# A change to a kernel

A Trainium2 kernel in Tile. Each change is traced through the code before it is run; then its result is given, and at the end why.

## The inputs

From the reference program:

~~~python
D_MODEL = 1024
BATCH = 1
SEQ = 512
DEPTH = 2
GRID_W = 64
CTX_LEN = 256
N_MIXERS = 4
EPS = 1e-6
F32 = jnp.float32
ML_HEADS = 4
ML_DK = 256
ML_DV = 512
ML_QK = ML_HEADS * ML_DK
ML_INNER = ML_HEADS * ML_DV
ML_CHUNK = 64
ML_SPLITS = (ML_QK, 2 * ML_QK, 2 * ML_QK + ML_INNER, 2 * ML_QK + 2 * ML_INNER, 2 * ML_QK + 3 * ML_INNER)
ML_PROJ = 2 * ML_QK + 3 * ML_INNER + 4 * ML_HEADS
AT_HEADS = 16
AT_KV_HEADS = 4
AT_GROUP = AT_HEADS // AT_KV_HEADS
AT_HEAD_DIM = 64
AT_WINDOW = 128
AT_BLOCK = 128
AT_Q = AT_HEADS * AT_HEAD_DIM
AT_KV = AT_KV_HEADS * AT_HEAD_DIM
AT_SPLITS = (AT_Q, AT_Q + AT_KV, AT_Q + 2 * AT_KV)
AT_PROJ = 2 * AT_Q + 2 * AT_KV
ROPE_BASE = 10000.0
SC_WIDTH = D_MODEL
SC_KSIZE = 3
SC_PROJ = 4 * SC_WIDTH
HG_EXPAND = 128
HG_HEADS = D_MODEL // HG_EXPAND
HG_FDIM = HG_HEADS * HG_EXPAND
HG_IDIM = D_MODEL
HG_HEAD_I = HG_IDIM // HG_HEADS
HG_CHUNK = 64
HG_SPLITS = (HG_FDIM, 2 * HG_FDIM, 3 * HG_FDIM, 3 * HG_FDIM + HG_IDIM)
def setup_inputs(seed: int = 0) -> dict:
    key = jax.random.key(seed)
    ks = iter(jax.random.split(key, 40))
    def nrm(shape, scale):
        return scale * jax.random.normal(next(ks), shape, F32)
    n_a, n_b, n_c, n_d = (_layers_of(m) for m in range(N_MIXERS))
    d = D_MODEL
    f_bias = jnp.linspace(3.0, 6.0, ML_HEADS, dtype=F32)
    ml_gate_b = jnp.stack([nrm((n_a, ML_HEADS), 0.1), f_bias + nrm((n_a, ML_HEADS), 0.1),
                           nrm((n_a, ML_HEADS), 0.1), f_bias + nrm((n_a, ML_HEADS), 0.1)], axis=1)
    return {
        'x': nrm((BATCH, SEQ, d), 1.0),
        'c': nrm((BATCH, d), 1.0),
        'ctx': nrm((BATCH, CTX_LEN, d), 1.0),
        'c_ctx': nrm((d,), 1.0),
        'ada_w': nrm((DEPTH, d, 3 * d), 0.5 * d ** -0.5),
        'ada_b': nrm((DEPTH, 3 * d), 0.02),
        'norm_g': 1.0 + nrm((DEPTH, d), 0.02),
        'ml_w_in': nrm((n_a, d, ML_PROJ), d ** -0.5),
        'ml_gate_b': ml_gate_b,
        'ml_head_g': 1.0 + nrm((n_a, ML_INNER), 0.02),
        'ml_w_out': nrm((n_a, ML_INNER, d), ML_INNER ** -0.5),
        'at_w_in': nrm((n_b, d, AT_PROJ), d ** -0.5),
        'at_q_g': 1.0 + nrm((n_b, AT_HEAD_DIM), 0.02),
        'at_k_g': 1.0 + nrm((n_b, AT_HEAD_DIM), 0.02),
        'at_sink': nrm((n_b, AT_HEADS), 1.0),
        'at_w_out': nrm((n_b, AT_Q, d), AT_Q ** -0.5),
        'sc_w_in': nrm((n_c, d, SC_PROJ), d ** -0.5),
        'sc_conv_w': nrm((n_c, SC_KSIZE, SC_WIDTH), SC_KSIZE ** -0.5),
        'sc_conv_b': nrm((n_c, SC_WIDTH), 0.02),
        'sc_w_out': nrm((n_c, SC_WIDTH, d), SC_WIDTH ** -0.5),
        'hg_w_in': nrm((n_d, d, HG_PROJ), d ** -0.5),
        'hg_f_b': nrm((n_d, 2, HG_FDIM), 0.1),
        'hg_lb': nrm((n_d, 2, DEPTH, HG_FDIM), 0.1),
        'hg_head_g': 1.0 + nrm((n_d, HG_IDIM), 0.02),
        'hg_w_out': nrm((n_d, HG_IDIM, d), HG_IDIM ** -0.5),
    }
def setup_inputs(seed=0):
    import zlib
    import numpy as np
    out = dict(_drawn_inputs(seed))
    spreads = {}
    factors = {'ada_b': 3.611,
     'norm_g': 8.0,
     'ml_head_g': 8.0,
     'at_q_g': 8.0,
     'at_k_g': 8.0,
     'at_sink': 8.0}
    for name, (base, spread) in spreads.items():
        noise = np.random.default_rng([zlib.crc32(name.encode()), seed]).standard_normal(out[name].shape)
        drawn = base * np.exp(spread * noise) if base else spread * noise
        out[name] = __import__('jax').numpy.asarray(drawn.astype(out[name].dtype))
    for name, factor in factors.items():
        out[name] = (out[name] * factor).astype(out[name].dtype)
    return out
~~~

## The kernel

This version passes the check below. Parts that the changes do not touch are left out, as marked.

~~~python
from contextlib import ExitStack
import concourse.bass as bass
import concourse.tile as tile
from concourse import mybir
from concourse.masks import make_identity
from concourse._compat import with_exitstack
F32 = mybir.dt.float32
F32R = mybir.dt.float32r
BF16 = mybir.dt.bfloat16
I32 = mybir.dt.int32
AF = mybir.ActivationFunctionType
ALU = mybir.AluOpType
AX = mybir.AxisListType
P = 128
D = 1024
KT = D // P
TL = 512
TC = 256
T = TL + TC
EPS = 1e-6
NH0 = 4
MAGIC = 196608.0
CLAMP = 30.0
NEG = -30000.0
BIG = -(2.0**100)
WARM, WARM2 = 36, 8
HEAD0 = "ooodommommommommodd"
MODS = (None, (3, 3, 2, 2), (3, 3, 2, 2), (4, 0, 0, 0))
ACTN = 2
PLAN = (
    ("q", 1, 0, 4),
    ("z", 1, 1, 5),
    ("q", 2, 7, 11),
    ("z", 2, 12, 16),
    ("q", 3, 15, 19),
    ("z", 3, 24, 24),
    ("w", 0, 10, 10),
    ("w", 1, 18, 23),
    ("w", 2, 28, 31),
    ("w", 3, 31, 31),
)
LO, LZ = ((1, 1), (0, 0)), ((0, 0), (1, 1))
LQ = ((1, 0), (1, 1), (0, 1), (0, 0))
LG = ((1, 0), (0, 1), (1, 0), (1, 0))
LW = ((1, 1), (1, 1), (1, 0), (1, 1))
RS0 = 1.34 * 2.0**62
PASSES = ((0, 0), (0, 1), (1, 0))
@with_exitstack
def hybrid_kernel(ctx: ExitStack, tc: tile.TileContext, a: dict, out: bass.AP, dbg=None):
    nc = tc.nc
    ve, se, ge, te, sy = nc.vector, nc.scalar, nc.gpsimd, nc.tensor, nc.sync
    dbg = dbg or {}
    sb = ctx.enter_context(tc.tile_pool(name="sb", bufs=1))
    dr = ctx.enter_context(tc.tile_pool(name="dr", bufs=1, space=bass.MemoryType.DRAM))
    sb0 = tc.alloc_tile_pool(name="sb0", bufs=1, reuse_waits="tile")
    ps0 = tc.alloc_tile_pool(name="ps0", bufs=1, space=bass.MemoryType.PSUM, reuse_waits="tile")
    cnt = [0]
    def mk(pool, shape, dt, tag, bufs=1, name=None):
        cnt[0] += 1
        return pool.tile(shape, dt, tag=tag, bufs=bufs, name=f"{name or tag}{cnt[0]}")
    def t_(shape, dt, tag, bufs=1):
        return mk(sb, shape, dt, tag, bufs)
    def t0(shape, dt, tag, bufs=1):
        return mk(sb0, shape, dt, tag, bufs)
    def big(name):
        return mk(ps0, [P, 1024], F32, "big", 3, name)
    def ch(name):
        return mk(ps0, [P, 1024], F32, "ch", 1, name)
    def tmp(n=T, dt=F32):
        return t0([P, n], dt, "tmp", 5)
    def f32(ap):
        return ap.bitcast(F32)
    def copy(eng, dst, src):
        if eng is se:
            se.copy(dst, src)
        else:
            eng.tensor_copy(dst, src)
    def split(src, hi, lo, he=None, le=None):
        copy(he or se, hi, src)
        return (le or ve).tensor_sub(lo, src, f32(hi))
    def tri(dst, src, d, nb):
        sgn = 1 - 2 * d
        ge.affine_select(out=dst, in_=src, pattern=[[0, nb], [sgn, P]], compare_op=ALU.is_ge,
                         fill=NEG, base=0, channel_multiplier=-sgn)
    vga, vgb = t0([P, 3072], F32, "vga"), t0([P, 3072], F32, "vgb")
    qkp = t0([P, 6144], F32, "qkp")
    stage = [v[:, 1024 * i : 1024 * i + 1024] for v, n in ((vga, 3), (vgb, 3), (qkp, 6)) for i in range(n)]
    stage.append(t0([P, 1024], F32, "qkt"))
    csil = t0([P, 2, KT], F32, "csil")
    ccol = t0([P, KT, 32], F32, "ccol")
    adab = t_([P, 2, 3, KT], F32, "adab")
    ng = t_([P, 2, KT], F32, "ng")
    hg = t_([P, 16], F32, "hg")
    gb = t_([P, 1], F32, "gb")
    small = [(csil, a["cct"]), (adab, a["adab"]), (ng, a["ng"]), (hg, a["hg"]), (gb, a["gb"])]
    def load_x(small=()):
        xs = [t_([P, 4, T], F32, n) for n in ("xa", "xb")]
        for j in range(KT):
            sy.dma_start(xs[j // 4][:, j % 4], a["xin"][:, j])
            for dst, src in small[j : j + 1]:
                sy.dma_start(dst, src)
        return xs, [xs[j // 4][:, j % 4] for j in range(KT)]
    _, x = load_x(small)
    loaded = [0]
    def ada0(c):
        r = []
        for i in range(4):
            st = stage[loaded[0] % len(stage)]
            loaded[0] += 1
            sy.dma_start(st, a["ada0"][c, i])
            r += [st[:, 0:TL], st[:, TL : 2 * TL]]
        return r
    st0 = [ada0(0)]
    ge.memset(ccol, 0.0)
    ones = t0([P, P], F32, "ones")
    ge.memset(ones, 1.0)
    zero = tmp()[:, 0:P]
    ge.memset(zero, 0.0)
    onesr = t0([P, P], F32R, "onesr")
    ve.tensor_copy(onesr, ones)
    zeror = t0([P, P], F32R, "zeror")
    ve.tensor_copy(zeror, zero)
    ident = t_([P, P], F32, "ident")
    make_identity(nc, ident)
    sel2 = t0([P, 2], F32, "sel2")
    ve.tensor_reduce(sel2, ident.rearrange("p (g r) -> p r g", g=4)[:, 0:2], axis=AX.X, op=ALU.add)
    tiny = t0([P, 1], F32, "tiny")
    ge.memset(tiny, 1e-37)
    modc = t_([P, 2, 3, KT, 2], F32, "modc")
    bp1 = t_([P, 2, KT], F32, "bp1")
    def load_w(src, le=None, he=None, raw=None):
        if raw is None:
            raw = t_([P, 1024], F32, "wraw", 2)
        sy.dma_start(raw, src)
        hi = t_([P, 1024], F32R, "whi", 3)
        lo = t_([P, 1024], F32R, "wlo", 3)
        split(raw, hi, lo, he, le)
        return [w.rearrange("p (k c) -> p k c", k=4) for w in (hi, lo)]
    def load_unit(arr, le=(0, 0)):
        return [load_w(arr[hf], (ve, ge)[le[hf]]) for hf in range(2)]
    def after(*insts):
        st = ExitStack()
        for i in insts:
            st.enter_context(tc.issue_after(getattr(i, "ins", i)))
        return st
    def mm3(outs, w, ms, first, last):
        for i, (s, m) in enumerate(PASSES):
            for o, mv in zip(outs, ms):
                te.matmul(o, w[s], mv[m], start=first and i == 0, stop=last and i == 2)
    def rsqrt(dst, v, y, w, prev=None, tiny=0.0):
        if prev is not None:
            with after(prev):
                tbl = se.preload_act_table_set("natural_log_exp_and_others")
            with after(tbl):
                se.activation(y, v, AF.Ln, bias=tiny)
        else:
            se.activation(y, v, AF.Ln)
        exp = se.activation(y, y, AF.Exp, scale=-0.5)
        ve.tensor_mul(w, y, y)
        ve.scalar_tensor_tensor(w, w, -0.5, v, ALU.mult, ALU.mult)
        return exp, ve.scalar_tensor_tensor(dst, w, 1.5, y, ALU.add, ALU.mult)
    def dots(layer, part, j, src, c2, vecs=(0, 1)):
        for v in vecs:
            junk = t0([P, 1024], BF16, "junk", 1)
            ve.tensor_tensor_reduce(
                out=junk, in0=src, in1=c2[:, v], scale=1.0, scalar=0.0,
                op0=ALU.mult, op1=ALU.add, accum_out=modc[:, layer, part, j, v : v + 1])
    def mod_quarter(R, srcs, c):
        for kk in range(2):
            for g in range(4):
                te.matmul(R[32 * g : 32 * g + 32], ccol[:, 4 * kk + g], srcs[4 * kk + g], start=kk == 0, stop=kk == 1)
        rt = tmp()[:, 0:TL]
        se.copy(rt, R)
        for q in range(4):
            te.matmul(R[:, 2 * q : 2 * q + 2], rt[:, q * P : (q + 1) * P], sel2, start=True, stop=True)
        js = slice(2 * c, 2 * c + 2)
        p4 = R[:, 0:8].rearrange("p (r j v) -> p r j v", r=2, v=2)
        ve.tensor_add(modc[:, 0, 0, js], p4[:, 0], adab[:, 0, 0, js, None].to_broadcast([P, 2, 2]))
        m = modc[:, 0, 1, js]
        ve.tensor_add(m, p4[:, 1], bp1[:, 0, js, None].to_broadcast([P, 2, 2]))
        ve.tensor_mul(m, m, ng[:, 0, js, None].to_broadcast([P, 2, 2]))
    HL = HC = None
    def hparts(k, lat=True, cx=True):
        r = []
        if lat:
            r.append((HL[:, 0, k], HL[:, 1, k]))
        if cx:
            r.append((HC[:, 0, k], HC[:, 1, k]))
        return r
    pst = ch("pstat")
    def warm(dst, n):
        for _ in range(n):
            te.matmul(dst[:, 0:TL], zeror, zeror[:, None, :].to_broadcast([P, 4, P]), start=True, stop=True)
    warm(pst, WARM)
    lastadd = []
    for js in ((0, 1, 2, 3), (4, 5), (6, 7)):
        for j in js:
            q = tmp()
            lastsq = se.activation(q, x[j], AF.Square)
            if j == 1:
                se.activation(csil, csil, AF.Silu)
                ve.tensor_copy(ccol[:, :, 0:2], csil.rearrange("p v k -> p k v"))
            if j == js[0]:
                ss = q
            else:
                with after(*lastadd):
                    lastadd = [ve.tensor_add(ss, ss, q)]
        for l, r in ((0, TL), (TL, T)):
            laststat = te.matmul(pst[:, l:r], ones, ss[:, l:r], start=(j == 3), stop=(j == 7))
    with after(*lastadd):
        ve.tensor_scalar(bp1, adab[:, :, 1], 1.0, None, op0=ALU.add)
    rstd = t0([P, T], F32, "bc0")
    v_, y_, w_ = tmp(), tmp(), tmp()
    def rs(l, r, prev=None):
        ve.tensor_scalar(v_[:, l:r], pst[:, l:r], 1.0 / D, EPS, op0=ALU.mult, op1=ALU.add)
        return rsqrt(rstd[:, l:r], v_[:, l:r], y_[:, l:r], w_[:, l:r], prev)
    rstd_exp, _ = rs(0, TL, lastsq)
    rs(TL, T)
    R = ch("R")
    mod_quarter(R[:, 0:TL], st0[0], 0)
    HL = t_([P, 2, KT, TL], F32R, "HL")
    HC = t_([P, 2, KT, TC], F32R, "HC")
    def enter(j, v, xr, hf):
        l, r = ((0, TL), (TL, T))[v]
        se.activation(hf[:, l:r], xr[:, l:r], AF.Identity,
                      scale=modc[:, 0, 1, j, v : v + 1], bias=modc[:, 0, 0, j, v : v + 1])
        dst = (HL, HC)[v]
        split(hf[:, l:r], dst[:, 0, j], dst[:, 1, j])
    wgt = t0([P, 3072], F32R, "s")
    acc = [big("pqk") for _ in range(3)]
    pbw = t0([P, 1024], F32R, "pb")
    warm(acc[0], WARM2)
    wq = [[load_w(a["w0"][0, u, 0]), None] for u in range(2)]
    st0.append(ada0(1))
    wq[0][1] = load_w(a["w0"][0, 0, 1])
    st0.append(ada0(2))
    raw = t_([P, 1024], F32, "wraw", 2)
    sy.dma_start(raw, a["w0"][0, 1, 1])
    split(raw, wgt[:, 2048:3072], pbw)
    wq[1][1] = [w.rearrange("p (k c) -> p k c", k=4) for w in (wgt[:, 2048:3072], pbw)]
    st0.append(ada0(3))
    wg = [wgt[:, i * 1024 : (i + 1) * 1024].rearrange("p (k c) -> p k c", k=KT) for i in range(2)]
    raw = t_([P, 1024], F32, "wraw", 2)
    sy.dma_start(raw, a["wg"])
    split(raw, wgt[:, 0:1024], wgt[:, 1024:2048])
    lastmm = None
    for j in range(KT):
        if j % 2 and j < KT - 1:
            c = j // 2 + 1
            with after(lastmm):
                mod_quarter(R[:, c % 2 * TL : c % 2 * TL + TL], st0[c], c)
        xr, hf = tmp(), tmp()
        ve.tensor_mul(xr, x[j], rstd)
        enter(j, 0, xr, hf)
        enter(j, 1, xr, hf)
        st, sp = j == 0, j == KT - 1
        hl, hc = hparts(j)
        wj = [[[wq[u][j // 4][m][:, j % 4, f * P : (f + 1) * P] for m in range(2)] for f in range(2)] for u in range(2)]
        for u in range(2):
            for f in range(2):
                mm3((acc[u][:, f * TL : (f + 1) * TL],), wj[u][f], [hl], st, sp)
        if j == 0:
            for u in range(2):
                te.matmul(acc[2][:, u * TL : (u + 1) * TL], zeror, zeror[:, None, :].to_broadcast([P, 4, P]),
                          start=True, stop=False)
        for u in (1, 0):
            for f in range(2):
                for i, (wi, m) in enumerate(PASSES):
                    lastmm = te.matmul(acc[2][:, u * TL + f * TC : u * TL + (f + 1) * TC], wj[u][f][wi], hc[m],
                                       start=False, stop=sp and f == 1 and i == 2)
    pg = ch("pgate")
    for j in range(KT):
        mm3((pg[:, 0:TL], pg[:, TL:T]), (wg[0][:, j], wg[1][:, j]), hparts(j), j == 0, j == KT - 1)
    c_d = dr.tile([16, P], F32, name="c_d")
    crow = t0([16, P], F32, "crow")
    qkp = t0([P, 6144], F32R, "qkp")
    qk = qkp.rearrange("p (m f t) -> p m f t", m=4, f=2)
    def evac(u, lat):
        for f in range(2):
            src = acc[u][:, f * TL : (f + 1) * TL] if lat else acc[2][:, u * TL + f * TC : u * TL + (f + 1) * TC]
            split(src, *(qk[:, 2 * u + m, f, 0:TL] if lat else qk[:, 2 * u + m, f, TL:T] for m in range(2)))
    evac(0, True)
    evac(1, False)
    evac(0, False)
    evac(1, True)
    pt = ch("pct")[0:16, 0:P]
    te.transpose(pt, csil.rearrange("p v k -> p (v k)"), ident)
    se.copy(crow, pt)
    sy.dma_start(c_d, crow)
    negM_d = dr.tile([64, T], F32, name="negM_d")
    mexp_d = dr.tile([64, T], F32, name="mexp_d")
    gcol = t0([P, 6, 8], F32, "gcol")
    ebcol = t0([P, 6, 8], F32, "ebcol")
    def gates(pg):
        rows = t0([P, 3072], F32, "vgb")
        f, i_, t2, t3 = [rows[0:64, i * T : (i + 1) * T] for i in range(4)]
        t4, f2 = tmp()[0:64], tmp()[0:64]
        se.activation(f, pg[0:64, 0:T], AF.Identity, bias=gb[0:64])
        se.activation(i_, pg[64:128, 0:T], AF.Identity, bias=gb[64:128])
        ve.tensor_scalar(t2, f, CLAMP, 0.0, op0=ALU.add, op1=ALU.min)
        ve.tensor_scalar(f, f, -CLAMP, None, op0=ALU.max)
        se.activation(f, f, AF.Exp, scale=-1.0)
        se.activation(f, f, AF.Ln, bias=1.0)
        ve.tensor_sub(f, t2, f)
        ve.tensor_scalar(t2, f, MAGIC, MAGIC, op0=ALU.add, op1=ALU.subtract)
        ve.tensor_sub(f, f, t2)
        def scan(dst, src, op):
            for r, (c0, l0) in ((slice(0, 32), (slice(TL, T), slice(0, TL))),
                                (slice(32, 64), (slice(T - 1, TL - 1, -1), slice(TL - 1, None, -1)))):
                ve.tensor_tensor_scan(dst[r, c0], src[r, c0], src[r, c0], 0.0, op0=op, op1=ALU.bypass)
                last = dst[r, T - 1 : T] if r.start == 0 else dst[r, TL : TL + 1]
                ve.tensor_tensor_scan(dst[r, l0], src[r, l0], src[r, l0], last, op0=op, op1=ALU.bypass)
        scan(t3, t2, ALU.add)
        scan(t2, f, ALU.add)
        fa, fb = t3, t2
        ve.tensor_scalar(f, i_, MAGIC, MAGIC, op0=ALU.add, op1=ALU.subtract)
        ve.tensor_sub(i_, i_, f)
        ve.tensor_sub(f, f, fa)
        ve.tensor_sub(i_, i_, fb)
        se.activation(i_, i_, AF.Exp)
        scan(t4, f, ALU.max)
        ve.tensor_add(fa, fa, t4)
        ve.tensor_add(fa, fa, fb)
        ve.tensor_scalar(f2, fa, 0.0, MAGIC, op0=ALU.min, op1=ALU.add)
# ... lines 325 to 328 left out
        sy.dma_start(mexp_d, fa)
        for src, dst in ((f, gcol), (i_, ebcol)):
            pt = ch("pgt")
            for b in range(6):
                te.transpose(pt[:, b * 64 : (b + 1) * 64], src[:, b * P : (b + 1) * P], ident[0:64, 0:64])
            p3 = pt[:, 0:384].rearrange("p (b c) -> p b c", b=6)
            for d in range(2):
                gates.last = ve.tensor_copy(dst[:, :, 4 * d : 4 * d + 4], p3[:, :, 32 * d : 32 * d + 4])
    def proj_ft(unit, f, name):
        pb = big(name)
        for k in range(KT):
            hi, lo = unit[k // 4]
            c = slice(f * P, (f + 1) * P)
            mm3((pb[:, 0:TL], pb[:, TL:T]), (hi[:, k % 4, c], lo[:, k % 4, c]), hparts(k), k == 0, k == KT - 1)
        return pb
    def q_k(h, between):
        qkp = t0([P, 6144], F32R, "qkp")
        v = qkp.rearrange("p (m f t) -> p m f t", m=4, f=2)
        for u in range(2):
            unit = load_unit(a["w0"][h, u])
            for f in range(2):
                pb = proj_ft(unit, f, "pqk")
                if u == f == 0:
                    between()
                split(pb[:, 0:T], v[:, 2 * u, f], v[:, 2 * u + 1, f])
        return qkp, v
    def scores(v):
        s = t0([P, 3584], F32, "s")
        for b in (4, 5, 0, 1, 2, 3):
            pb = big("psc")
            ks = slice(b * P, (b + 1) * P)
            for f in range(2):
                w = (v[:, 2, f, ks], v[:, 3, f, ks])
                lat, cx = [[(v[:, 0, f, l:r], v[:, 1, f, l:r])] for l, r in ((0, TL), (TL, T))]
                if b < 4:
                    mm3((pb[:, 0:TL],), w, lat, f == 0, f == 1)
                else:
                    mm3((pb[:, 0:TL], pb[:, TL:T]), w, lat + cx, f == 0, f == 1)
            o, n = (b * TL, TL) if b < 4 else (2048 + (b - 4) * T, T)
            scores.last = se.mul(s[:, o : o + n], pb[:, 0:n], 0.0625)
        return s
    def decay(h, s, qkp):
# ... lines 371 to 374 left out
        def col(t, b, d):
            return t[:, b, 4 * d + h : 4 * d + h + 1]
        def rows(d):
            nM[d] = t0([P, T], F32, f"bc{d}")
            sy.dma_start(nM[d], negM_d[32 * d + h : 32 * d + h + 1].partition_broadcast(P))
            nD[d] = tmp()
            tri(nD[d].rearrange("p (b t) -> p b t", t=P), nM[d].rearrange("p (b t) -> p b t", t=P), d, 6)
        def ebl(d, b, *ranges):
            e = tmp()
            l, r = b * P, (b + 1) * P
            se.activation(e[:, l:r], nD[d][:, l:r], AF.Exp, bias=col(gcol, b, d))
            for lo, hi in ranges:
                se.activation(e[:, lo:hi], nM[d][:, lo:hi], AF.Exp, bias=col(gcol, b, d))
            return e
        def mul(dst, e, d, b, s_ap):
            ve.scalar_tensor_tensor(dst, e, col(ebcol, b, d), s_ap, ALU.mult, ALU.mult)
        def den_split(acc):
            hl = [tmp(T, F32R), tmp(T, F32R)]
            split(acc, hl[0], hl[1])
            return hl
        def floor(d):
            f = t0([P, T], F32, f"bc{d}")
            sy.dma_start(f, mexp_d[32 * d + h : 32 * d + h + 1].partition_broadcast(P))
            return f
        def den_mm(hl, floor, den):
            pd = ch("pden")
            for i in range(2):
                for lo, hi in ((0, TL), (TL, T)):
                    te.matmul(pd[:, lo:hi], onesr, hl[i][:, lo:hi], start=(i == 0), stop=(i == 1))
            t = tmp()
            se.activation(t, pd[:, 0:T], AF.Abs)
            ve.tensor_max(den, t, floor)
            return den
        rows(1)
        acc = tmp()
        e = ebl(1, 4, (0, TL))
        mul(B4, e[:, 0:640], 1, 4, S4[:, 0:640])
# ... lines 412 to 414 left out
        mul(B5[:, TL:640], e[:, 640:T], 1, 5, S5[:, 640:T])
        ge.tensor_add(acc[:, 0:TL], B4[:, 0:TL], B5[:, 0:TL])
        ge.tensor_add(acc[:, TL:640], B4[:, TL:640], S5[:, TL:640])
        ge.tensor_copy(acc[:, 640:T], B5[:, TL:640])
        for b in range(4):
            sj = s[:, b * TL : (b + 1) * TL]
# ... lines 421 to 423 left out
            if b:
                mul(sj[:, 0:l], e[:, 0:l], 1, b, sj[:, 0:l])
                ge.tensor_add(acc[:, 0:l], acc[:, 0:l], sj[:, 0:l])
        ge.tensor_add(acc[:, 0:TL], acc[:, 0:TL], pbt[:, 0:TL])
        hl = den_split(acc)
        fl = floor(1)
        yield
        db = den_mm(hl, fl, t0([P, T], F32, "rowt"))
        rows(0)
        acc = tmp()
        e = ebl(0, 4, (0, TL), (640, T))
        mul(S4, e, 0, 4, S4)
        e = ebl(0, 5, (0, TL))
        mul(S5[:, 0:TL], e[:, 0:TL], 0, 5, S5[:, 0:TL])
        mul(S5[:, 640:T], e[:, 640:T], 0, 5, S5[:, 640:T])
        ge.tensor_add(acc[:, 0:TL], S4[:, 0:TL], S5[:, 0:TL])
        ge.tensor_copy(acc[:, TL:640], S4[:, TL:640])
        ge.tensor_add(acc[:, 640:T], S4[:, 640:T], S5[:, 640:T])
        for b in range(4):
            sj = s[:, b * TL : (b + 1) * TL]
            l, r = b * P, (b + 1) * P
            e = ebl(0, b, *([(r, TL)] if b < 3 else []))
            mul(sj[:, l:TL], e[:, l:TL], 0, b, sj[:, l:TL])
            ge.tensor_add(acc[:, l:TL], acc[:, l:TL], sj[:, l:TL])
        hl = den_split(acc)
        fl = floor(0)
        yield
        df = den_mm(hl, fl, fl)
        ve.reciprocal(df, df)
        ve.tensor_mul(df, df, db)
        se.activation(db, db, AF.Square, scale=EPS**0.5)
# ... lines 455 to 469 left out
        for b in (4, 5, 0, 1, 2, 3):
            o, n = (b * TL, TL) if b < 4 else (2048 + (b - 4) * T, T)
            hi, lo = qkp[:, o : o + n], plo[b]
            split(s[:, o : o + n], hi, lo)
            pl[b] = (hi, lo)
        yield pl, db
    def v_proj(h, vv):
        def load(c):
            w = load_w(a["w0"][h, 2 + c // 2, c % 2])
            return [m.rearrange("p a b -> p (a b)").rearrange("p (k e) -> p k e", k=2) for m in w]
        ws = [load(0), load(1)]
        yield
        pbs = [big("pv") for _ in range(3)]
        acc = [pbs[n // 2][:, TL * (n % 2) : TL * (n % 2) + TL] for n in range(6)]
        for c in range(4):
            w = ws[c]
            for n in range(6):
                for k in (2 * c, 2 * c + 1):
                    hk = [(HL[:, m, k, n * P : (n + 1) * P] if n < 4 else HC[:, m, k, (n - 4) * P : (n - 3) * P])
                          for m in range(2)]
                    mm3((acc[n],), hk, [(w[0][:, k % 2], w[1][:, k % 2])], k == 0, k == KT - 1)
                if c == 3:
                    split(acc[n], vv[0][:, n], vv[1][:, n])
                if c == 0 and n == 1:
                    yield
            if c < 2:
                ws.append(load(c + 2))
            yield
    def pv(vv, pl, db, s):
        H = s[:, 0 : 4 * T].rearrange("p (e t) -> p e t", e=4)
        ss = tmp()
        for e in range(4):
            pb = big("ppv")
            ec = slice(e * P, (e + 1) * P)
            for n, b in enumerate((4, 5, 0, 1, 2, 3)):
                hi, lo = pl[b]
                for i, (v, m) in enumerate(((0, hi), (0, lo), (1, hi))):
                    te.matmul(pb[:, 0:TL], vv[v][:, b, ec], m[:, 0:TL], start=(n == 0 and i == 0), stop=(n == 5 and i == 2))
                    if b >= 4:
                        te.matmul(pb[:, TL:T], vv[v][:, b, ec], m[:, TL:T], start=(n == 0 and i == 0), stop=(n == 1 and i == 2))
            se.copy(H[:, e], pb[:, 0:T])
            if e == 0:
                se.activation(ss, pb[:, 0:T], AF.Square)
            else:
                sq = tmp()
                lastsq = se.activation(sq, pb[:, 0:T], AF.Square)
                (ge if e < 3 else ve).tensor_add(ss, ss, sq)
        hl = [tmp(T, F32R), tmp(T, F32R)]
        split(ss, hl[0], hl[1])
        return H, (H, hl, lastsq, db)
    def normalise(H, hl, lastsq, db):
        pb = ch("pss")
        for i in range(2):
            for lo, hi in ((0, TL), (TL, T)):
                te.matmul(pb[:, lo:hi], onesr, hl[i][:, lo:hi], start=(i == 0), stop=(i == 1))
        v = tmp()
        ve.scalar_tensor_tensor(v, pb[:, 0:T], 1.0 / 512, db, ALU.mult, ALU.add)
        r = t0([P, T], F32, "bc0")
        rsqrt(r, v, tmp(), tmp(), lastsq, tiny)
        for e in range(4):
            (ge if e % 2 else ve).tensor_mul(H[:, e], H[:, e], r)
    def o_z(h, finish, pre=None, between=None):
# ... lines 532 to 537 left out
        for half in range(2):
            uo = load_unit(a["w0"][h, 4 + 2 * half], (0, 0) if h else LO[half])
            so = []
            for f in range(2):
                pb = proj_ft(uo, f, "po")
                if half == f == 0 and between:
                    between()
                t = so_t[f]
                se.activation(t, pb[:, 0:T], AF.Tanh, scale=0.5)
                so.append(t)
                if pre:
                    pre(2 * half + f, t)
                if not h:
                    yield
            if h:
                yield
            uz = load_unit(a["w0"][h, 5 + 2 * half], (0, 0) if h else LZ[half])
            for f in range(2):
                e = 2 * half + f
                pb = proj_ft(uz, f, "pz")
                t = tmp() if h else xb[:, 2 + f]
                for l, r in [(TL, T), (0, TL)] if h == 3 and e == 3 else [(0, T)]:
                    se.activation(t[:, l:r], pb[:, l:r], AF.Tanh, scale=0.5)
                    ve.scalar_tensor_tensor(t[:, l:r], t[:, l:r], 1.0, pb[:, l:r], ALU.add, ALU.mult)
                    finish(e, t, so[f], l, r)
                if not h:
                    yield
            if h:
                yield
    def w_out(h, g, parts, done=None, ws=None):
        for u in range(4):
            hi, lo = ws[u] if ws else load_w(a["wo0"][h, u], ge)
            for f in range(2):
                dt = 2 * u + f
                pb = big("pwo")
                c = slice(f * P, (f + 1) * P)
                for e in range(4):
                    mm3([pb[:, l:r] for _, l, r in parts], (hi[:, e, c], lo[:, e, c]),
                        [(g[0][:, e, l:r], g[1][:, e, l:r]) for _, l, r in parts], e == 0, e == 3)
                for v, l, r in parts:
# ... lines 578 to 582 left out
    LAT, CTX = (0, 0, TL), (1, TL, T)
    def run(gen):
        for _ in gen:
            pass
    gates(pg)
    s = scores(qk)
    ve.tensor_scalar(hg, hg, 0.25, None, op0=ALU.mult)
    todo = [(0, 2, j, 2) for j in range(KT)] + [(1, p, j, 2 if p < 2 else 1) for p in range(3) for j in range(KT)]
    c2 = stage = None
    def mods_at(rows, slots):
        nonlocal c2, stage
        c2 = rows.rearrange("p (v k) -> p v k", v=2)
        sy.dma_start(rows, c_d.rearrange("r k -> (r k)").partition_broadcast(P))
        stage = slots
    def mods(n):
        for _ in range(min(n, len(todo))):
            layer, part, j, nv = todo.pop(0)
            st = stage.pop(0)
            stage.append(st)
            sy.dma_start(st, a["ada"][layer, j, :, part])
            dots(layer, part, j, st, c2, range(nv))
    def mods_fix(*what):
        for layer, part, nv in what:
            m = modc[:, layer, part, :, 0:nv]
            b = (bp1[:, layer] if part == 1 else adab[:, layer, part])[:, :, None].to_broadcast([P, KT, nv])
            ve.tensor_add(m, m, b)
            if part == 1:
                ve.tensor_mul(m, m, ng[:, layer, :, None].to_broadcast([P, KT, nv]))
    vga, vgb = t0([P, 3072], F32, "vga"), t0([P, 3072], F32, "vgb")
    mods_at(vga[:, 0:2048], [vga[:, 2048:3072]] + [vgb[:, 1024 * i : 1024 * i + 1024] for i in range(3)])
    xa = t_([P, 4, T], F32, "xa")
    def keep(e, t, so, l, r):
        ve.scalar_tensor_tensor(xa[:, e], so, 1.0, t, ALU.add, ALU.mult)
# ... lines 616 to 618 left out
    next(dec)
    first = [gates.last, scores.last]
    for what in HEAD0:
        if what == "o":
# ... lines 623 to 625 left out
        else:
            with after(*first):
                mods(1)
            first = []
    vgb = t0([P, 3072], F32R, "vgb")
    vv = [t_([P, 6, 512], F32R, "xb"), vgb.rearrange("p (t e) -> p t e", t=6)]
    run(v_proj(0, vv))
    H, norm = pv(vv, *pl, s)
    def gate0():
        nonlocal g, xs, x
        normalise(*norm)
        g = [m.rearrange("p (e t) -> p e t", e=4) for m in (t0([P, 3072], F32R, "vga"), vgb)]
        for e in range(4):
            t = tmp()
            ve.scalar_tensor_tensor(t, xa[:, e], hg[:, e : e + 1], H[:, e], ALU.mult, ALU.mult)
            split(t, g[0][:, e], g[1][:, e])
        xs, x = load_x()
        mods_fix((0, 2, 2))
    for h in range(1, NH0):
# ... lines 645 to 665 left out
        def pre(e, so, H=H):
            ve.scalar_tensor_tensor(so, so, 1.0, H[:, e], ALU.add, ALU.mult)
        def gated(e, t, so, l, r, g=g, h=h):
            t = t[:, l:r]
            ve.scalar_tensor_tensor(t, t, hg[:, 4 * h + e : 4 * h + e + 1], so[:, l:r], ALU.mult, ALU.mult)
            split(t, g[0][:, e, l:r], g[1][:, e, l:r])
        rows = t0([P, 6144], F32, "qkp")
        mods_at(rows[:, 0:2048], [rows[:, 1024 * i : 1024 * i + 1024] for i in range(2, 6)])
# ... lines 674 to 676 left out
    def sums(part, ss):
        _, l, r = part
        def done(dt):
            if dt == 0:
                se.activation(ss, x[0][:, l:r], AF.Square)
            else:
                sq = tmp()[:, 0 : r - l]
                done.last = se.activation(sq, x[dt][:, l:r], AF.Square)
                ve.tensor_add(ss, ss, sq)
        return done
    def norm1(part, ss, h1, prev, pb, ones, scratch):
        v, l, r = part
        te.matmul(pb, ones, ss, start=True, stop=True)
        w = scratch()
        ve.tensor_scalar(w, pb, 1.0 / D, EPS, op0=ALU.mult, op1=ALU.add)
        rsqrt(ss, w, scratch(), scratch(), prev)
        for j in range(KT):
            xr = scratch()
            ve.tensor_mul(xr, x[j][:, l:r], ss)
            se.activation(xr, xr, AF.Identity, scale=modc[:, 1, 1, j, v : v + 1], bias=modc[:, 1, 0, j, v : v + 1])
            split(xr, h1[:, 0, j], h1[:, 1, j], se, ge if l != TC or j % 2 else ve)
    ss1 = [t0([P, TC], F32, "bc0"), t0([P, TC], F32, "bc1"), xs[1][:, 0, TL:T]]
    w3a, w3s = t0([P, 6, 4, 256], F32R, "qkp"), t0([P, 3584], F32R, "s")
    w3b = w3s[:, 0:2048].rearrange("p (m k c) -> p m k c", m=2, k=4)
    ws = []
    for u in range(4):
        hi, lo = (w3a[:, 2 * u], w3a[:, 2 * u + 1]) if u < 3 else (w3b[:, 0], w3b[:, 1])
        raw = t_([P, 1024], F32, "wraw", 2)
        sy.dma_start(raw, a["wo0"][3, u])
        split(raw.rearrange("p (k c) -> p k c", k=4), hi, lo)
        ws.append((hi, lo))
    kunit = load_unit(a["w1"][0])
    vunit = [load_w(a["w1"][1, 0])]
# ... lines 710 to 712 left out
    vh = [pbt[:, 0:1024], w3s[:, 2048:3072]]
    split(raw, *vh)
    vunit.append([m.rearrange("p (k c) -> p k c", k=4) for m in vh])
    HC, HL = t_([P, 2, KT, TC], F32R, "HC"), t_([P, 2, KT, TL], F32R, "HL")
    norms = []
    for part, ss, h1 in zip((CTX, (0, 0, TC), (0, TC, TL)), ss1, (HC, HL[:, :, :, 0:TC], HL[:, :, :, TC:TL])):
        sums_p = sums(part, ss)
        run(w_out(3, g, (part,), sums_p, ws))
        norms.append((part, ss, h1, sums_p.last))
        if len(norms) < 3:
            norm1(*norms[-1], ch("pstat")[:, 0:TC], ones, lambda: tmp()[:, 0:TC])
    ps0.release()
    sb0.release()
    sb1 = tc.alloc_tile_pool(name="sb1", bufs=1, reuse_waits="tile")
    ps1 = tc.alloc_tile_pool(name="ps1", bufs=1, space=bass.MemoryType.PSUM, reuse_waits="tile")
    def t1(shape, dt, tag, bufs=1):
        return mk(sb1, shape, dt, tag, bufs)
    def tmp1(dt=F32):
        return t1([P, TL], dt, "tmp1", 4)
    def bank(name, tag="b1", bufs=2):
        return mk(ps1, [P, 512], F32, tag, bufs, name)
    sy.dma_start(xs[0][:, :, TL:T], a["cs"])
    cos, sin = xs[0][:, 0:2, TL:T], xs[0][:, 2:4, TL:T]
    def two(ap):
        return ap.rearrange("p (a b) -> p a b", a=2)
# ... lines 738 to 756 left out
    def proj1(unit, h, dsts):
        for k in range(KT):
            w = unit[k // 4]
            for f, dst in enumerate(dsts):
                c = slice(f * P, (f + 1) * P)
                mm3((dst,), (w[0][:, k % 4, c], w[1][:, k % 4, c]), [(h[:, 0, k], h[:, 1, k])], k == 0, k == KT - 1)
    def heads4(unit, cx, g0, en, steps=1, slots=None):
        n = TC if cx else TL
# ... lines 765 to 778 left out
    def rope(qa, qb, en):
        t, u = tmp1(), tmp1()
        en.tensor_mul(two(u), two(qb), sin)
        en.tensor_mul(two(t), two(qa), sin)
        en.tensor_mul(two(qa), two(qa), cos)
        en.tensor_mul(two(qb), two(qb), cos)
        ve.tensor_sub(qa, qa, u)
        ve.tensor_add(qb, qb, t)
    def regroup(qa, qb, n):
        hl = dr.tile([2, 64, 4, n], F32, name=f"hl{cnt[0]}")
        for o, q in enumerate((qa, qb)):
            hi, lo = tmp1(F32R)[:, 0:n], q.bitcast(F32R)
            split(q, hi, lo)
            for m, src in enumerate((hi, lo)):
                sy.dma_start(hl[m, 32 * o : 32 * o + 32].rearrange("q i t -> (q i) t"), f32(src))
        return hl
    KH = t1([P, 4, T], F32R, "KH")
    KL = t1([P, 4, T], F32R, "KL")
    V = t1([P, 6, 4, P], F32R, "V")
    def keys(unit, part):
# ... lines 799 to 802 left out
        pn = bank("Lss", "po", 1)[:, 0:n]
        te.matmul(pn, bd, s0, start=True, stop=True)
        v_, y, w = tmp1()[:, 0:n], tmp1()[:, 0:n], tmp1()[:, 0:n]
        ve.tensor_scalar(v_, pn, 1.0 / 64, EPS, op0=ALU.mult, op1=ALU.add)
# ... lines 807 to 809 left out
        if v == 0:
            rope(qa, qb, ve)
        hl = regroup(qa, qb, n)
        for m, dst in ((1, KL), (0, KH)):
            for p in (0, 64):
                ge.dma_start(dst[p : p + 64, :, l:r], hl[m])
        yield
    def values(unit, blocks):
        for b in blocks:
            pv_ = bank("Lv", "T", 2)[:, 0:256]
            for k in range(KT):
                hk = [(HL[:, m, k, b * P : (b + 1) * P] if b < 4 else HC[:, m, k, (b - 4) * P : (b - 3) * P])
                      for m in range(2)]
                w = unit[k // 4]
                mm3((pv_,), hk, [(w[0][:, k % 4], w[1][:, k % 4])], k == 0, k == KT - 1)
            p3 = pv_.rearrange("p (g e) -> p g e", g=4)
            split(p3, V[:, b, :, 0:64], V[:, b, :, 64:128])
    def queries(g, slots=None):
        unit = load_unit(a["w1"][2 + 2 * g], LQ[g])
# ... lines 829 to 831 left out
        for n in range(4):
            te.matmul(pn[:, 4 * n : 4 * n + 4], s0[:, n * P : (n + 1) * P], bd[:, 0:4], start=True, stop=True)
        nrm = t1([P, 3, 16], F32, "nrm", 2)
        v, y, w = nrm[:, 0], nrm[:, 1], nrm[:, 2]
        ve.tensor_scalar(v, pn, 1.0 / 64, EPS, op0=ALU.mult, op1=ALU.add)
        ve.tensor_scalar(y.bitcast(I32), v.bitcast(I32), 1, 0x3FFFFFFF, op0=ALU.logical_shift_right, op1=ALU.bitwise_xor)
        ve.tensor_scalar(y, y, RS0, None, op0=ALU.mult)
# ... lines 839 to 842 left out
        rope(qa, qb, ve)
        hl = regroup(qa, qb, TL)
        Q = t1([P, 4, TL], F32R, "Q", 2)
        for m in range(2):
            ge.dma_start(Q[64 * m : 64 * m + 64], hl[m])
        yield Q, y
    ones1 = t1([P, P], F32, "ones1")
# ... lines 850 to 856 left out
    sy.dma_start(raw, a["w1"][1, 1])
    split(raw.rearrange("p (k c) -> p k c", k=4), vh[:, 0], vh[:, 1])
    vunit[1] = (vh[:, 0], vh[:, 1])
    kl = keys(kunit, LAT)
# ... lines 861 to 874 left out
    def prob():
        i = prn[0] % 8
        prn[0] += 1
        return prow[:, i] if i < 6 else prow2[:, i - 6]
    def gate_z(g):
        unit = load_unit(a["w1"][3 + 2 * g], LG[g])
        sz = xs[1][:, :, TL:T] if g % 2 else szt
        for f in range(2):
            pz = bank("Lz")
            proj1([(m[:, :, f * P : (f + 1) * P], o[:, :, f * P : (f + 1) * P]) for m, o in unit], HL, (pz,))
            t = sz[:, 2 * f : 2 * f + 2]
            se.activation(t, two(pz), AF.Tanh, scale=0.5)
            ve.scalar_tensor_tensor(t, t, 1.0, two(pz), ALU.add, ALU.mult)
            yield sz
    def span(n):
        return max(n - 1, 0), min(n + 1, 3)
    def front(g, n, Q, rq):
# ... lines 892 to 898 left out
        for p2 in range(2):
            sc = mk(ps1, [P, 1536], F32, "sc", 1, "Lsc")
            for e in range(2):
                i = 2 * p2 + e
                lc = sc[:, 1024 : 1024 + w] if e else sc[:, 512 - w : 512]
                te.matmul(lc, Q[:, i, ts], KL[:, g, k0:k1], start=True, stop=False)
                te.matmul(lc, Q[:, i, ts], KH[:, g, k0:k1], start=False, stop=False)
                if 0 < n < 3:
                    te.matmul(lc.rearrange("p (b t) -> p b t", b=3)[:, 0:3:2], identr, mask[:, 0:3:2], start=False, stop=True)
                else:
                    te.matmul(lc, identr, mask[:, 1:3] if n == 0 else mask[:, 0:2], start=False, stop=True)
                dst = sc[:, 512 + e * TC : 512 + (e + 1) * TC]
                te.matmul(dst, Q[:, i, ts], KL[:, g, TL:T], start=True, stop=False)
                te.matmul(dst, Q[:, i, ts], KH[:, g, TL:T], start=False, stop=True)
            both = sc[:, 512 - w : 1024 + w].rearrange("p (e c) -> p e c", e=2)
            ve.tensor_reduce(nmx[:, 0, 2 * p2 : 2 * p2 + 2], both, axis=AX.X, op=ALU.max, negate=True)
            for e in range(2):
                i = 2 * p2 + e
# ... lines 917 to 932 left out
    def back(g, n, pr, sz, G):
# ... lines 934 to 938 left out
        for bi, (kb, *at) in enumerate(blocks):
            pt = bank("LT", "T", 2)
            for i in range(4):
                c = at[i % 2] * P
                te.transpose(pt[:, i * P : (i + 1) * P], pr[i][:, c : c + P], ident)
            hl = t1([P, 2, 512], F32R, "PT", 2)
            split(pt, hl[:, 0], hl[:, 1])
            for m in range(2):
                te.matmul(po, V[:, kb, g], hl[:, m], start=(bi == 0 and m == 0), stop=(bi == len(blocks) - 1 and m == 1))
        o2 = t1([P, 2, P], F32, "o2")
        pov = po.rearrange("p (a b t) -> p a b t", a=2, b=2)
        for e in range(2):
            pp = slice(64 * e, 64 * e + 64)
            se.copy(o2[pp], pov[0:64, :, e])
            ve.tensor_add(o2[pp], o2[pp], pov[64:128, :, e])
        last = (g, n) in LASTS
        en = ve if last else ge
        en.tensor_mul(o2, o2, sz[:, n // 2 : 4 : 2, P * (n % 2) : P * (n % 2) + P])
        split(o2, G[:, 0, :, ts], G[:, 1, :, ts], se if last else ge, en)
    ve.tensor_scalar(modc[:, 1, 2, :, 0:1], modc[:, 1, 2, :, 0:1], 0.5, None, op0=ALU.mult)
    def w_out1(g, G):
        for u in range(2):
            w = [m.rearrange("p a b -> p (a b)").rearrange("p (e c) -> p e c", e=2) for m in load_w(a["wo1"][g, u], (ve, ge)[LW[g][u]])]
            for f in range(4):
                dt = 4 * u + f
                pb = bank("Lwo")
                c = slice(f * P, (f + 1) * P)
                for e in range(2):
                    mm3((pb,), (w[0][:, e, c], w[1][:, e, c]), [(G[:, 0, e], G[:, 1, e])], e == 0, e == 1)
                ve.scalar_tensor_tensor(x[dt][:, 0:TL], pb, modc[:, 1, 2, dt, 0:1], x[dt][:, 0:TL], ALU.mult, ALU.add)
            yield
    def w_out_last(G):
        ws = [[m.rearrange("p a b -> p (a b)").rearrange("p (e c) -> p e c", e=2) for m in load_w(a["wo1"][3, u], (ve, ge)[LW[3][u]])]
              for u in range(2)]
        for half in range(2):
            ts = slice(256 * half, 256 * half + 256)
            for u, w in enumerate(ws):
                for fp in range(2):
                    pb = bank("Lwo")
                    for b in range(2):
                        c = slice((2 * fp + b) * P, (2 * fp + b + 1) * P)
                        for e in range(2):
                            mm3((two(pb)[:, b],), (w[0][:, e, c], w[1][:, e, c]), [(G[:, 0, e, ts], G[:, 1, e, ts])],
                                e == 0, e == 1)
                    for b in range(2):
# ... lines 984 to 988 left out
    LASTS = ((3, 1), (3, 3))
# ... lines 990 to 995 left out
    def beside(at):
        for what in PLAN:
            g = what[1]
            for _ in range(sum(p == at for p in what[2:])):
                if what[0] == "q":
                    if g not in qg:
                        qg[g] = queries(g)
                    Qs[g] = next(qg[g])
                elif what[0] == "z":
                    if g not in zg:
                        zg[g] = gate_z(g)
                    szs[g] = next(zg[g])
                else:
                    if g not in wos:
                        wos[g] = w_out_last(Gs[g]) if g == 3 else w_out1(g, Gs[g])
                    next(wos[g])
# ... lines 1012 to 1023 left out
def layout(inp):
    import numpy as np
    d = {}
    C = np.ascontiguousarray
# ... lines 1028 to 1036 left out
    def unit(w):
        return w.reshape(2, 4, P, 256).transpose(0, 2, 1, 3).reshape(2, P, 1024)
# ... lines 1039 to 1057 left out
    def pick(c0, g):
        cols = [c0 + 64 * (4 * g + i) + idx[o] for o in range(2) for i in range(4)]
        cols = np.array(cols).reshape(2, 4, 32).transpose(0, 2, 1)
        return unit(w[:, cols.reshape(-1)])
# ... lines 1062 to 1068 left out
    d["bd"] = np.tile(np.eye(4, dtype=np.float32), (32, 32))
# ... lines 1070 to 1075 left out
def kernel(**inputs):
# ... lines 1077 to 1081 left out
    aps = {k: nc.dram_tensor(k, v.shape, mybir.dt.from_np(v.dtype), kind="ExternalInput").ap() for k, v in arrays.items()}
    o = nc.dram_tensor("out_0_dram", (KT, P, TL), F32, kind="ExternalOutput").ap()
    with tile.TileContext(nc) as tc:
        hybrid_kernel(tc, aps, o)
    r = _run(nc, [arrays], core_ids=[0])
# ... lines 1087 to 1089 left out
~~~

## The check

Each version is built for the chip and then run in the instruction-level simulator with its race detector on. The run must end, and the outputs must be finite and agree with the reference within bounds. A version can fail by a data race, a semaphore race, a deadlock, NaN or inf, wrong values, a read of memory that it has not written, or a refusal by the build. The simulator fills memory that was never written with NaN and refuses most reads of bytes that still belong to an earlier tile. Tile gives a tile its slot at its first write; tiles of one tag take their slots in the order in which the code first writes them, while other ready work may be reordered; a deadlock over slots is found when the kernel is built.

## Change 1, to the kernel above

~~~diff
--- before.py
+++ after.py
@@ -23,7 +23,7 @@
 CLAMP = 30.0
 NEG = -30000.0
 BIG = -(2.0**100)
-WARM, WARM2 = 36, 8
+WARM, WARM2 = 36, 16
 HEAD0 = "ooodommommommommodd"
 MODS = (None, (3, 3, 2, 2), (3, 3, 2, 2), (4, 0, 0, 0))
 ACTN = 2
@@ -146,7 +146,8 @@
     def mm3(outs, w, ms, first, last):
         for i, (s, m) in enumerate(PASSES):
             for o, mv in zip(outs, ms):
-                te.matmul(o, w[s], mv[m], start=first and i == 0, stop=last and i == 2)
+                mm = te.matmul(o, w[s], mv[m], start=first and i == 0, stop=last and i == 2)
+        return mm
     def rsqrt(dst, v, y, w, prev=None, tiny=0.0):
         if prev is not None:
             with after(prev):
@@ -165,20 +166,23 @@
             ve.tensor_tensor_reduce(
                 out=junk, in0=src, in1=c2[:, v], scale=1.0, scalar=0.0,
                 op0=ALU.mult, op1=ALU.add, accum_out=modc[:, layer, part, j, v : v + 1])
-    def mod_quarter(R, srcs, c):
+    def mod_rows(R, srcs):
         for kk in range(2):
             for g in range(4):
                 te.matmul(R[32 * g : 32 * g + 32], ccol[:, 4 * kk + g], srcs[4 * kk + g], start=kk == 0, stop=kk == 1)
         rt = tmp()[:, 0:TL]
         se.copy(rt, R)
+        return rt
+    def mod_cols(R, rt, c):
         for q in range(4):
-            te.matmul(R[:, 2 * q : 2 * q + 2], rt[:, q * P : (q + 1) * P], sel2, start=True, stop=True)
+            mm = te.matmul(R[:, 2 * q : 2 * q + 2], rt[:, q * P : (q + 1) * P], sel2, start=True, stop=True)
         js = slice(2 * c, 2 * c + 2)
         p4 = R[:, 0:8].rearrange("p (r j v) -> p r j v", r=2, v=2)
         ve.tensor_add(modc[:, 0, 0, js], p4[:, 0], adab[:, 0, 0, js, None].to_broadcast([P, 2, 2]))
         m = modc[:, 0, 1, js]
         ve.tensor_add(m, p4[:, 1], bp1[:, 0, js, None].to_broadcast([P, 2, 2]))
         ve.tensor_mul(m, m, ng[:, 0, js, None].to_broadcast([P, 2, 2]))
+        return mm
     HL = HC = None
     def hparts(k, lat=True, cx=True):
         r = []
@@ -193,7 +197,7 @@
             te.matmul(dst[:, 0:TL], zeror, zeror[:, None, :].to_broadcast([P, 4, P]), start=True, stop=True)
     warm(pst, WARM)
     lastadd = []
-    for js in ((0, 1, 2, 3), (4, 5), (6, 7)):
+    for js in ((0, 1, 2, 3), (4, 5, 6, 7)):
         for j in js:
             q = tmp()
             lastsq = se.activation(q, x[j], AF.Square)
@@ -214,10 +218,13 @@
     def rs(l, r, prev=None):
         ve.tensor_scalar(v_[:, l:r], pst[:, l:r], 1.0 / D, EPS, op0=ALU.mult, op1=ALU.add)
         return rsqrt(rstd[:, l:r], v_[:, l:r], y_[:, l:r], w_[:, l:r], prev)
+    R = ch("R")
+    R = [R[:, 0:TL], R[:, TL : 2 * TL]]
+    rt = mod_rows(R[0], st0[0])
     rstd_exp, _ = rs(0, TL, lastsq)
-    rs(TL, T)
-    R = ch("R")
-    mod_quarter(R[:, 0:TL], st0[0], 0)
+    xr_0, hf_0 = tmp(), tmp()
+    xr0 = ve.tensor_mul(xr_0[:, 0:TL], x[0][:, 0:TL], rstd[:, 0:TL])
+    cols0 = mod_cols(R[0], rt, 0)
     HL = t_([P, 2, KT, TL], F32R, "HL")
     HC = t_([P, 2, KT, TC], F32R, "HC")
     def enter(j, v, xr, hf):
@@ -225,11 +232,19 @@
         se.activation(hf[:, l:r], xr[:, l:r], AF.Identity,
                       scale=modc[:, 0, 1, j, v : v + 1], bias=modc[:, 0, 0, j, v : v + 1])
         dst = (HL, HC)[v]
-        split(hf[:, l:r], dst[:, 0, j], dst[:, 1, j])
+        hi = se.copy(dst[:, 0, j], hf[:, l:r])
+        ve.tensor_sub(dst[:, 1, j], hf[:, l:r], f32(dst[:, 0, j]))
+        return hi
+    hi_0 = enter(0, 0, xr_0, hf_0)
+    with after(xr0, hi_0):
+        rs(TL, T)
+        ve.tensor_mul(xr_0[:, TL:T], x[0][:, TL:T], rstd[:, TL:T])
+        enter(0, 1, xr_0, hf_0)
     wgt = t0([P, 3072], F32R, "s")
     acc = [big("pqk") for _ in range(3)]
     pbw = t0([P, 1024], F32R, "pb")
-    warm(acc[0], WARM2)
+    with after(cols0):
+        warm(acc[0], WARM2)
     wq = [[load_w(a["w0"][0, u, 0]), None] for u in range(2)]
     st0.append(ada0(1))
     wq[0][1] = load_w(a["w0"][0, 0, 1])
@@ -248,17 +263,21 @@
         if j % 2 and j < KT - 1:
             c = j // 2 + 1
             with after(lastmm):
-                mod_quarter(R[:, c % 2 * TL : c % 2 * TL + TL], st0[c], c)
-        xr, hf = tmp(), tmp()
-        ve.tensor_mul(xr, x[j], rstd)
-        enter(j, 0, xr, hf)
-        enter(j, 1, xr, hf)
+                rt = mod_rows(R[c % 2], st0[c])
+        if j:
+            xr, hf = tmp(), tmp()
+            ve.tensor_mul(xr, x[j], rstd)
+            enter(j, 0, xr, hf)
+            enter(j, 1, xr, hf)
         st, sp = j == 0, j == KT - 1
         hl, hc = hparts(j)
         wj = [[[wq[u][j // 4][m][:, j % 4, f * P : (f + 1) * P] for m in range(2)] for f in range(2)] for u in range(2)]
         for u in range(2):
             for f in range(2):
-                mm3((acc[u][:, f * TL : (f + 1) * TL],), wj[u][f], [hl], st, sp)
+                lastmm = mm3((acc[u][:, f * TL : (f + 1) * TL],), wj[u][f], [hl], st, sp)
+            if not u and j % 2 and j < KT - 1:
+                with after(lastmm):
+                    mod_cols(R[c % 2], rt, c)
         if j == 0:
             for u in range(2):
                 te.matmul(acc[2][:, u * TL : (u + 1) * TL], zeror, zeror[:, None, :].to_broadcast([P, 4, P]),
~~~

### Trace

1. Hunks in diff order.
 a. `WARM2` goes from 8 to 16: more zero matmuls into `acc[0][:, 0:TL]`, tag `big`.
 b. `mm3` returns its last matmul.
 c. `mod_quarter` is cut into `mod_rows` (eight matmuls into R, `rt = tmp()`, `se.copy(rt, R)`) and `mod_cols` (four matmuls into R columns 0:8, three VectorE ops into `modc`).
 d. The statistic groups become `(0,1,2,3), (4,5,6,7)`: tag `tmp`, PSUM tile `pst`.
 e. `R = ch("R")` and `mod_rows(R[0], st0[0])` move above `rs(0, TL, lastsq)`; `xr_0, hf_0` and `xr0` are added; `mod_cols` follows. Tags `ch` (bufs 1) and `tmp` (bufs 5).
 f. `enter` returns the ScalarE copy; latent entry for j=0 comes first, then `rs(TL, T)` and the context entry under `after(xr0, hi_0)`.
 g. `warm(acc[0], WARM2)` is placed under `after(cols0)`.
 h. In the j loop `mod_rows` and `mod_cols` are separated by the u=0 matmuls; j=0 skips the entry already made.

2. WARM2 = 16. Does a larger count leave bad data? Each warm matmul has `start=True, stop=True` on zero operands, and the j=0 call of `mm3` on `acc[0]` starts with `start=first and i == 0`, so it clears the bits and overwrites. TensorE writes land in issue order. The count has no effect on values.

3. `mm3` return. Is `mm` always bound? PASSES has three entries and every printed call supplies an output. Bound on all of them.

4. Statistic groups. Group one: j = 0..3, `ss = q0`, adds of q1, q2, q3; after the inner loop j is 3, so `start=(j == 3)` is true and stop is false. Group two: `ss = q4`, adds of q5, q6, q7; j is 7, start false, stop true. The bank of 0:512 and the bank of 512:768 each receive one starting matmul and one accumulating matmul. The total is still the sum over eight tiles.
 Slots with five `tmp` buffers: zero, q0, q1, q2, q3 take five; q4 takes zero's slot once `zeror` is copied; q5, q6, q7 follow releases of q1, q2, q3 after their adds. No held tile waits on a later one here.

5. The order of first writes in hunk e. Which tile holds tag `ch` when R is first written? `pst = ch("pstat")` is `mk(ps0, [P, 1024], F32, "ch", 1, name)`: one buffer, 4 KiB per partition, two banks. The three `big` tiles take six banks, so the eight are full and `ch` has exactly one slot. `R = ch("R")` needs that slot at its first write, which is the first matmul of `mod_rows(R[0], st0[0])`: `te.matmul(R[32 * g : ...], ccol[:, 4 * kk + g], ...)` with kk = 0, g = 0.

6. When is `pst` done? Its readers are both in `rs`: `ve.tensor_scalar(v_[:, l:r], pst[:, l:r], ...)`, once for 0:512 and once for 512:768. Before the change both calls stood above R. Now both stand below the first write of R. The release of `pst` depends on all its accessors, so R's first matmul must be scheduled after both tensor_scalar instructions.

7. Can the scheduler save this by lifting the two reads over R's first write? The first suspicion is a chain through `after(xr0, hi_0)`: hi_0 needs `modc`, which needs R. That edge applies only to instructions on the engine of each named instruction. `hi_0` is a ScalarE copy, and the second `tensor_scalar` is a VectorE op, so it gets an edge only to `xr0`. `xr0` needs `rstd[:, 0:TL]`, not R. The issue edge alone therefore does not close a cycle for the pst read.

8. The correction in step 7 leaves the `tmp` order to test. Both pst readers write `v_`, a tile of tag `tmp`. Which `tmp` tile is first written before it? Although `v_, y_, w_ = tmp(), tmp(), tmp()` is called earlier, slots go by first write. In code order after the statistics the first writes are: rt by `se.copy(rt, R)` in `mod_rows`; then v_ by the first `tensor_scalar`; y_ by the Ln activation; w_ by `ve.tensor_mul(w, y, y)`; xr_0 by `xr0`; hf_0 by `enter(0, 0, ...)`.
 Tiles of one tag are first written in the order the code writes them, so v_ gets its slot only after rt does.
 Following the links:
 - v_'s first write comes after rt's first write (tag `tmp`);
 - rt's first write, `se.copy(rt, R)`, reads the eight matmuls' result in R;
 - R's first matmul needs the one `ch` slot;
 - the slot is freed by the release of `pst`;
 - the release of `pst` needs `tensor_scalar(v_[:, 0:TL], pst[:, 0:TL], ...)`, which is v_'s first write.
 This is a closed cycle, whatever engine runs first. Five `tmp` buffers do not matter, since the link is order, not count; the single `ch` buffer is what binds.

9. Would the slots otherwise suffice? Live together: rt, v_, y_, w_, xr_0 make five; hf_0 waits for rt, which is free after the four `mod_cols` matmuls. Those need only rt and `sel2`. v_, y_, w_ stay live until `rs(TL, T)`. No second cycle arises there, as hi_0 can run on rt's old slot.

10. Hunk f operands. `f32(dst[:, 0, j])` and the se.copy into F32R are what `split` did. `rs(TL, T)` passes `prev=None`, so no table load is forced. xr_0's columns TL:T are written before `enter(0, 1)` reads them. This closes.

11. Hunk h. j=1: c = 1, `mod_rows(R[1], st0[1])`, then entry for j=1, u=0 matmuls, `mod_cols(R[1], rt, 1)` writes modc for tiles 2 and 3, first read at j=2. j=3: c=2 gives tiles 4 and 5; j=5: c=3 gives 6 and 7, before j=6. j=0 and j=7 make no call. The edge in `after(lastmm)` names an earlier TensorE instruction. rt, xr, hf are three of five slots. The values come out in time.

12. Weighing. The arithmetic, indices and accumulation flags hold. The one fault is that R takes the single `ch` slot before `pst` is read, while the `tmp` order puts rt ahead of v_. It holds on every schedule and is found over slots when the kernel is built, before any race or value can show. The forecast is a deadlock.

Verdict before the run: it deadlocks (chance of passing: 4 in 100).

### Result

The version deadlocked.

~~~text
DeadlockException: Deadlock detected!
Tile R35_185 (needed by I-186, InstMatmult from kernel.py::172) is waiting for a slot of tag 'ch' of pool 'ps0' (bufs=1); all of that tag's slots are held by pstat22_115.
Tile vga92_788 (needed by I-1124, InstDMACopy from kernel.py::621) is waiting for a slot of tag 'vga' of pool 'sb0' (bufs=1); all of that tag's slots are held by vga1_66.
Tile whi110_844 (needed by I-846, InstTensorCopy from kernel.py::75) is waiting for a slot of tag 'whi' of pool 'sb' (bufs=3); all of that tag's slots are held by whi47_251, whi50_257, whi53_267.
Tile wraw117_954 (needed by I-955, InstDMACopy from kernel.py::134) is waiting for a slot of tag 'wraw' of pool 'sb' (bufs=2); all of that tag's slots are held by wraw109_842, wraw112_848.
If the tiles on a line above must be live at the same time, raise bufs= for their tag or give some of them another tag.
  line 1103, in kernel: with tile.TileContext(nc) as tc:
~~~

## Trying a fix

Step 8 found it: I-186 is `mod_rows`' first matmul, R35_185 is R, and pstat22_115 is `pst`, holding the one `ch` slot. The repair must read both halves of `pst` into `v_` above R's first write; eight full PSUM banks exclude another buffer.

~~~diff
--- before.py
+++ after.py
@@ -216,6 +216,7 @@
     rstd = t0([P, T], F32, "bc0")
     v_, y_, w_ = tmp(), tmp(), tmp()
+    for l, r in ((0, TL), (TL, T)):
+        ve.tensor_scalar(v_[:, l:r], pst[:, l:r], 1.0 / D, EPS, op0=ALU.mult, op1=ALU.add)
     def rs(l, r, prev=None):
-        ve.tensor_scalar(v_[:, l:r], pst[:, l:r], 1.0 / D, EPS, op0=ALU.mult, op1=ALU.add)
         return rsqrt(rstd[:, l:r], v_[:, l:r], y_[:, l:r], w_[:, l:r], prev)
     R = ch("R")
~~~

`v_` now precedes `rt` in tag `tmp`, and both reads of `pst` precede R, so `ch` is freed without needing R. The order becomes `v_`, `rt`, `y_`, `w_`, `xr_0`, `hf_0`: five live tiles, and `hf_0` takes the slot of `rt` after `mod_cols`, which needs no later `tmp` tile. The context columns of `v_` only wait longer. A fault further on that the build hid is the remaining risk; passing is likely. Chance of passing: 86 in 100.

The patched version passed the check.

The run confirms that the cycle is gone; the patched version was not run on a chip. The patch cures the fault, adding no order between R and `pst` beyond the shared slot's. It gives up the `xr0` edge on the context `tensor_scalar`. "The repair must read both halves" is too strong: another tag for `rt` would by the code also break the link, untested. No hunk was tested alone.

## Why change 1 failed

The rule is the stated one that tiles of one tag are first written in code order, while a one-buffer slot passes on only after its holder's last reader. Together they closed the cycle across two tags. The message shows the slot wait; the link through `tmp` is inferred from that rule and the code. Before the change both `rs` calls stood above R, so `v_` came before `rt`.

On a chip. The build stops while the instructions are being ordered, so no program exists and nothing reaches a chip.

The trace in hindsight. Step 8 decided the case, with steps 5 and 6 giving the single slot and the readers of `pst`; these steps hold. The `tmp` link of step 8 is not named in the message, but the patched version, which puts `v_` ahead of `rt`, builds. Step 7 looks only at the data that `xr0` reads. `xr0` is also the first write of `xr_0`, which comes after `rt` in tag `tmp`, so its edge on the context `tensor_scalar` closes a second cycle through R, and "The one fault" in step 12 leaves it out. The patch removes both cycles at once, so the passing run does not tell them apart. The values of steps 2, 3, 4 and 11 agree with the passing run, since those edits stand in it unchanged. Step 9's claim that `hf_0` can wait for the slot of `rt` also fits: `hf_0` keeps its tag there and no second deadlock appeared. No step rested on left-out lines.

To carry over. When a change moves the first write of a tile earlier and all slots of its tag are still held, list the accesses that the holder of the slot has yet to see. Check whether any of them must wait, through data, an issue edge or the first-write order of another tag, for something that depends on the new tile.
